# A change to a kernel

A Trainium2 kernel in raw Bass. Each change is traced through the code before it is run; then its result is given, and at the end why.

## The inputs

From the reference program:

~~~python
D_MODEL = 1024
BATCH = 1
SEQ = 256
DEPTH = 1
GRID_W = 64
CTX_LEN = 256
HEAD_DIM = 64
ROPE_THETA = 10000.0
NORM_EPS = 1e-6
F32 = jnp.float32
A_HEADS = 4
A_QK = HEAD_DIM
A_V = 2 * HEAD_DIM
A_QBLOCK = 128
B_HEADS = 4
B_DK = HEAD_DIM // 2
B_DV = HEAD_DIM
B_GATE_RANK = 16
B_GATE_TAU = 16.0
B_CHUNK = 64
C_HEADS = 4
C_DH = HEAD_DIM
NA_ROWS = 8
NA_COLS = 16
A_WIDTH = A_HEADS * A_V
B_WIDTH = B_HEADS * B_DV
C_WIDTH = C_HEADS * C_DH
MIX_WIDTH = A_WIDTH + B_WIDTH + C_WIDTH
IN_SIZES = (A_HEADS * 2 * A_QK, A_HEADS * 2 * A_QK, A_WIDTH,
            B_HEADS * B_DK, B_HEADS * B_DK, B_WIDTH, B_WIDTH, 2 * B_GATE_RANK,
            C_WIDTH, C_WIDTH, C_WIDTH)
IN_WIDTH = sum(IN_SIZES)
N_GROUPS = 4
EXPERTS_PER_GROUP = 8
N_EXPERTS = N_GROUPS * EXPERTS_PER_GROUP
TOP_K = 2
EXPERT_HIDDEN = 512
MOE_BLOCK = 128
DEPTH_2 = 2
CHUNK = 64
Q_BLOCK = 128
EPS = 1e-6
A_HEADS_2 = 8
A_NOPE = 64
A_ROPE = 32
A_VDIM = 64
A_QLORA = 256
A_KVLORA = 128
B_DIM = 64
POOL_CH = 64
def setup_inputs(seed=0):
    out = dict(first_inputs(seed))
    for name, value in second_inputs(seed + 1).items():
        if name != "x":
            out[name + "_2"] = value
    return out
def setup_inputs(seed=0):
    import zlib
    import numpy as np
    out = dict(_drawn_inputs(seed))
    spreads = {}
    factors = {'diff_sub_g': 3.909,
     'gla_b_decay': 3.305,
     'gla_norm_g': 5.83,
     'na_rel_bias': 50.343,
     'b_router_group': 7.248,
     'b_router_expert': 3.128,
     'q_norm_g_2': 3.09,
     'kv_norm_g_2': 3.105,
     'b_group_2': 8.0,
     'b_expert_2': 2.843,
     'final_g_2': 21.352,
     'pool_scale_2': 3.116}
    for name, (base, spread) in spreads.items():
        noise = np.random.default_rng([zlib.crc32(name.encode()), seed]).standard_normal(out[name].shape)
        drawn = base * np.exp(spread * noise) if base else spread * noise
        out[name] = jnp.asarray(drawn.astype(out[name].dtype))
    for name, factor in factors.items():
        out[name] = (out[name] * factor).astype(out[name].dtype)
    return out
~~~

## The kernel

This version passes the check below. Parts that the changes do not touch are left out, as marked.

~~~python
from contextlib import ExitStack
import numpy as np
import concourse.bass as bass
from concourse import mybir
F32 = mybir.dt.float32
I32 = mybir.dt.int32
ALU = mybir.AluOpType
ACT = mybir.ActivationFunctionType
AX = mybir.AxisListType.X
P = 128
D = 1024
KD = D // P
S = 256
# ... lines 14 to 123 left out
w_sel w_selg w_g w_raw w_gT w_got w_ct w_comb_sb w_up w_silu w_hid w_ht w_hsb w_y w_ysb p2_mm p2_s p2_v st_mm pool_w head_s head_v final_gain moe_mm fin_x
# ... lines 125 to 137 left out
        self.sems, self.n = sems, {name: 0 for name in sems}
# ... lines 139 to 143 left out
class Stage:
# ... lines 145 to 147 left out
        self.sems = plan.sems
    def slot(self, i, j):
        if i is None:
# ... lines 151 to 157 left out
    def landed(self, turn, i, j):
        slot = self.slot(i, j)
        if i is None:
# ... lines 161 to 165 left out
        self.sems, self.n, self.pos = sems, {"piece_used": 0, "up_used": 0}, 0
# ... lines 167 to 200 left out
def hybrid_kernel(nc, ins, out):
# ... lines 202 to 206 left out
    with ExitStack() as ctx:
        def sb(name, cols, dt=F32, rows=P):
            return ctx.enter_context(nc.sbuf_tensor(name, [rows, cols], dt))[:, :]
        sems = {name: ctx.enter_context(nc.semaphore(name)) for name in SEMS}
# ... lines 211 to 232 left out
        psum = ctx.enter_context(nc.psum_tensor("psum", [P, 8, 512], F32))
# ... lines 234 to 612 left out
        def residual_dve(dve, at, link, bank, done, gate=None, quarters=False):
            if done == "out_mm":
                at(done, 2)
            for t in range(NT):
# ... lines 617 to 622 left out
                if gate is not None:
# ... lines 624 to 640 left out
        def norm_dve(dve, at, link, scale, shift, by_partition=False):
# ... lines 642 to 648 left out
            for b in range(2):
                dve.wait_ge(*at.plus("x_T", b + 1))
                for k in (2 * b, 2 * b + 1):
                    src = ps[4 + b][:, S * (k % 2):S * (k % 2) + S]
                    if shift is None:
# ... lines 654 to 658 left out
        def norm_act(act, at, scale, shift):
            squares_act(act, at)
            for b in range(2, 4):
                act.wait_ge(*at.plus("x_T", b + 1))
                for k in (2 * b, 2 * b + 1):
                    src = ps[4 + b][:, S * (k % 2):S * (k % 2) + S]
                    ins_ = act.activation(h2T[:, k, :], src, ACT.Identity, scale=scale[:, k:k + 1],
                                          bias=0.0 if shift is None else shift[:, k, 0:1])
# ... lines 667 to 675 left out
        def idle_pe(pe, n, bank=6):
# ... lines 677 to 806 left out
        def each_round(eng, name, at, which, per_turn, round_, last_round=None, done=None, apart=0):
# ... lines 808 to 811 left out
            def one(turn, i, own):
                n = eng.snap(more)
                if last_round is None:
# ... lines 815 to 834 left out
        def experts_pe(pe, at, plan, which, part):
            route_pe(pe, at, which)
            win = windows["pe"]
            at_once = experts_of(which)
            w = W * at_once
            n_col = P // w
            wide = D // n_col
            blocks = wide // P
            stage = plan.stage(NE // at_once)
            def slot_ready(turn, i, j):
                pe.wait_ge(*stage.landed(turn, i, j))
                return slot_at(stage.slot(i, j))
            def pair_of(i, e):
                first = stage.slot(i, 2 * e)
                if i is not None:
                    return ring[:, first:first + 2, :]
                if e == 0:
                    return arena[:, 16896:16896 + 2 * SLOT].rearrange("p (u n) -> p u n", u=2)
                gate = slot_at(stage.slot(None, 2))
                return bass.AP(tensor=gate.tensor, offset=gate.offset, ap=[gate.ap[0], (20992 - 6144, 2), (1, SLOT)])
            def gather():
                for t in range(NT):
                    for j in range(n_col):
                        mm = pe.matmul(G[w * j:w * j + w, 0:wide], sel[:, t, 0:w], xn[:, t, wide * j:wide * j + wide],
                                       start=(t == 0), stop=(t == NT - 1))
                mm.then_inc(sems["w_g"], 1)
            def turn_gathered():
                for b in range(blocks):
                    mm = pe.transpose(GT[:, P * b:P * b + P], raw[:, P * b:P * b + P], ident)
                mm.then_inc(sems["w_gT"], 1)
            def chosen_rows(k, e):
                o = P * (k % blocks) + w * (k // blocks) + W * e
                return got[:, o:o + W]
            def turn_gates():
                for t in range(NT):
                    mm = pe.transpose(U[:, S + P * t:S + P * t + P], sel_gate[:, t, :], ident)
                mm.then_inc(sems["w_ct"], 1)
            def combine():
                for t in range(NT):
                    for n in range(n_col):
                        r = slice(w * n, w * n + w)
                        out_ = ps[n][:, S * t:S * t + S] if which == 1 else ps[2 * t + n]
                        mm = pe.matmul(out_, comb[r, P * t:P * t + P], y_sb[r, 0:S * at_once], start=False, stop=True,
                                       skip_group_check=True)
                return mm
            def up(turn, i):
                out_ = lambda j: U[quadrant(j), 0:2 * P].rearrange("p (u n) -> p u n", u=2)
                if which == 1:
                    for piece in range(4):
                        wt = slot_ready(turn, i, piece).rearrange("p (k u q n) -> p k u q n", k=2, u=2, q=4)
                        for kk in range(2):
                            k = 2 * piece + kk
                            for j in range(4):
                                mm = pe.matmul(out_(j), chosen_rows(k, 0), wt[:, kk, :, j, :],
                                               start=(k == 0), stop=(k == KD - 1))
                else:
                    for piece in range(4):
                        slot_ready(turn, i, piece)
                    for k in range(KD):
                        for j in range(4):
                            e, half = j // 2, j % 2
                            wt = pair_of(i, e)[:, :, S * k + P * half:S * k + P * half + P]
                            mm = pe.matmul(out_(j), chosen_rows(k, e), wt, start=(k == 0), stop=(k == KD - 1))
                mm.then_inc(sems["w_up"], 1)
            def down(turn, i):
                if which == 2:
                    pair = [slot_ready(turn, i, 4 + e).rearrange("p (k n) -> p k n", k=2) for e in range(2)]
                    for half in range(2):
                        for j in range(4):
                            n, e = j // 2, j % 2
                            src = 2 * e + half
                            mm = pe.matmul(Y[quadrant(j), :], hidT[:, W * src:W * src + W],
                                           pair[e][:, half, 512 * n:512 * n + 512], start=(half == 0), stop=(half == 1))
                for piece in range(2 if which == 1 else 0):
                    wt = slot_ready(turn, i, 4 + piece).rearrange("p (k n) -> p k n", k=2)
                    for kk in range(2):
                        k = 2 * piece + kk
                        for j in range(4):
                            mm = pe.matmul(Y[quadrant(j), 0:S], hidT[:, W * k:W * k + W], wt[:, kk, S * j:S * j + S],
                                           start=(k == 0), stop=(k == 3))
                mm.then_inc(sems["w_y"], 1)
# ... lines 916 to 926 stand in the diff
                combine()
                pe.wait_ge(sems["w_hid"], v)
                pe.transpose(U[:, 0:P], hid, ident).then_inc(sems["w_ht"], 1)
                pe.wait_ge(sems["w_raw"], v + (part + 1))
                turn_gathered()
                pe.wait_ge(sems["w_hsb"], v)
                down(turn, i)
            def done(own):
                next_extra(pe, "pe", own + 1)
                pe.wait_ge(sems["w_y"], pe.snap(win))
                pe.sem_inc(sems["piece_used"], ROUND - UP)
            v = pe.snap(win)
            pe.wait_ge(sems["w_sel"], v + (part + 1))
            gather()
            pe.wait_ge(sems["w_raw"], v + (part + 1))
            turn_gathered()
            each_round(pe, "pe", at, which, TURN, round_, done=done, apart=1)
            v = pe.snap(win)
            pe.wait_ge(sems["w_ysb"], v + (part + 1))
            pe.wait_ge(sems["w_comb_sb"], v + (part + 1))
            combine().then_inc(sems["moe_mm"], 1)
        def experts_act(act, at, which, part):
            route_act(act, at)
            win = windows["act"]
            wide = S * experts_of(which)
            def gathered(count):
                act.wait_ge(sems["w_g"], count)
                act.activation(raw[:, 0:wide], G[:, 0:wide], ACT.Copy).then_inc(sems["w_raw"], 1)
            def round_(turn, i, own, last):
                act.reg_add(win, win, 1)
                v = act.snap(win)
                act.wait_ge(sems["w_up"], v)
                act.activation(silu_sb, U[:, 0:P], ACT.Silu).then_inc(sems["w_silu"], 1)
                gathered(v + (part + 1))
                act.wait_ge(sems["w_ht"], v)
                act.activation(hidT, U[:, 0:P], ACT.Copy).then_inc(sems["w_hsb"], 1)
                act.wait_ge(sems["w_y"], v)
                act.activation(y_sb[:, 0:wide], Y[:, 0:wide], ACT.Copy).then_inc(sems["w_ysb"], 1)
            gathered(act.snap(win) + (part + 1))
            each_round(act, "act", at, which, 1, round_, done=lambda own: next_extra(act, "act", own + 1))
        def experts_dve(dve, at, link, which, part, scale, shift):
            win, currents = windows["dve"], windows["cur"]
            at_once = experts_of(which)
            w = W * at_once
            n_col = P // w
            blocks = D // n_col // P
            ids = C0["slot32"][:, 0:W]
            it = now[:, 0:4 * at_once].rearrange("p (r e) -> p r e", e=at_once)
            split = lambda x: x[:, 0:P * blocks].rearrange("p (b j s) -> p b j s", b=blocks, s=w)
            by_chunk = lambda x: x.rearrange("p (j b) -> p b j", b=blocks).unsqueeze(3).broadcast_to([P, blocks, n_col, w])
            def current(ins_):
                ins_.then_inc(sems["w_cur"], 1)
                dve.reg_add(currents, currents, 1)
                dve.wait_ge(sems["w_cur"], dve.snap(currents))
            def marks():
                for t in range(NT):
                    ins_ = dve.tensor_tensor(sel[:, t, 0:w].rearrange("p (e s) -> p e s", e=at_once),
                                             ids.unsqueeze(1).broadcast_to([P, at_once, W]),
                                             it[:, t, :].unsqueeze(2).broadcast_to([P, at_once, W]), ALU.is_equal)
                ins_.then_inc(sems["w_sel"], 1)
            def gates(count):
                dve.wait_ge(sems["w_sel"], count)
                for t in range(NT):
                    full = [P, n_col, at_once, W]
                    ins_ = dve.tensor_tensor(sel_gate[:, t, :].rearrange("p (n e s) -> p n e s", n=n_col, e=at_once),
                                             sel[:, t, 0:w].rearrange("p (e s) -> p e s", e=at_once).unsqueeze(1)
                                             .broadcast_to(full),
                                             it[:, NT + t, :].unsqueeze(1).unsqueeze(3).broadcast_to(full), ALU.mult)
                ins_.then_inc(sems["w_selg"], 1)
            def gathered(count):
                dve.wait_ge(sems["w_gT"], count)
                ins_ = dve.tensor_tensor(split(got), split(GT), by_chunk(scale), ALU.mult)
                if shift is not None:
                    current(ins_)
                    ins_ = dve.tensor_tensor(split(got), split(got), by_chunk(shift), ALU.add)
                ins_.then_inc(sems["w_got"], 1)
            def round_(turn, i, own, last):
                dve.reg_add(win, win, 1)
                v = dve.snap(win)
                dve.wait_ge(sems["w_selg"], v + part)
                if last:
                    current(dve.tensor_copy(it, ranks[:, :, bass.ds(own * at_once + at_once, at_once)]))
                else:
                    current(dve.tensor_scalar(it[:, 0:NT, :], it[:, 0:NT, :], -float(W), None, ALU.add))
                marks()
                if last:
                    next_extra(dve, "dve", own + 1)
                dve.wait_ge(sems["w_silu"], v)
# ... lines 1015 to 1017 left out
                dve.wait_ge(sems["w_ct"], v)
                gates(v + (part + 1))
                dve.wait_ge(sems["w_hsb"], v)
                dve.tensor_copy(comb, U[:, S:2 * S]).then_inc(sems["w_comb_sb"], 1)
                gathered(v + (part + 1))
# ... lines 1023 to 1026 left out
            gathered(v + (part + 1))
            dve.memset(comb, 0.0).then_inc(sems["w_comb_sb"], 1)
# ... lines 1029 to 1031 left out
            gates(v + (part + 1))
# ... lines 1033 to 1085 left out
        def second_block_pe(pe, at, plan, piece_ready):
            for layer in range(2):
# ... lines 1088 to 1095 left out
                for part in range(2):
                    for c in range(2):
                        for k in range(KD):
                            col = 256 * part + P * c
                            mm = pe.matmul(ps[4 + part][:, S * c:S * c + S], w[:, k, col:col + P], h2T[:, k, :],
# ... lines 1101 to 1106 left out
                def tokens_mm(part):
                    for t in range(NT):
                        for k in range(KD):
                            mm = pe.matmul(ps[6 + part][:, S * t:S * t + S], h2T[:, k, P * t:P * t + P],
                                           w[:, k, S * part:S * part + S], start=(k == 0), stop=(k == KD - 1))
# ... lines 1112 to 1362 left out
        def _(pool):
# ... lines 1364 to 1390 left out
            for dram, part in zip(gates_dram, (2, 5)):
                pool.dma_start(dram.rearrange("(k p) -> p k", p=P), modT[:, KD * part:KD * part + KD, 0],
# ... lines 1393 to 1422 left out
        def _(pe):
# ... lines 1424 to 1521 left out
            def part(h, d, name, a, n):
# ... lines 1523 to 1525 left out
            def blocks_mm(dst, d, key, query, s0, t0, n):
                for h in range(4):
                    mm = pe.matmul(dst(h), part(h, d, key, s0, n), part(h, d, query, t0, n), start=True, stop=True)
# ... lines 1529 to 1550 left out
            for s in range(2):
                for d in range(2):
                    for h in range(4):
                        mm = pe.matmul(ps[4 + h][:, S * s:S * s + S], part(h, d, "ctx_k", P * s, P),
                                       part(h, d, "ctx_q", 0, S), start=(d == 0), stop=(d == 1))
# ... lines 1556 to 1582 left out
        def _(act):
# ... lines 1584 to 1626 left out
            def gates():
                act.wait_ge(*at("z_bias"))
                link(act.activation(ze, ze, ACT.Exp))
                act.activation(ze, ze, ACT.Ln, bias=1.0).then_inc(sems["z_ln"], 1)
# ... lines 1631 to 1645 left out
            for n, (kind, of, what, i, who) in enumerate(UNITS):
                if kind != "X" and of != piece:
# ... lines 1648 to 1652 left out
                    if of == 5:
                        gates()
# ... lines 1655 to 1699 left out
        def _(dve):
# ... lines 1701 to 1752 left out
            def gates():
                dve.wait_ge(*at("gate_z", 2))
                for d in range(2):
                    link(dve.tensor_scalar(zg[:, d, :].rearrange("p (g n) -> p g n", g=4), psum[:, 0:4, P * d:P * d + P],
                                           PT["gla_b_decay"][:, d:d + 1], None, ALU.add))
                dve.scalar_tensor_tensor(ze, zg, -1.0, zg, ALU.mult, ALU.min).then_inc(sems["z_bias"], 1)
                dve.wait_ge(*at("z_ln"))
                link(dve.scalar_tensor_tensor(zg, zg, 0.0, ze, ALU.min, ALU.subtract))
                link(dve.tensor_scalar(zg, zg, 1.0 / 16.0, None, ALU.mult))
                for d in range(2):
                    for s in range(2):
                        ins_ = dve.tensor_tensor_scan(pre[:, d, s, :], ones[:, 0:1].broadcast_to([P, S]),
                                                      zg[:, d, S * s:S * s + S], 0.0, ALU.mult, ALU.add)
                link(ins_)
                link(dve.tensor_copy(cols[:, 0:1], pre[:, 1, 0, S - 1:S]))
                link(dve.tensor_tensor(pre[:, 1, :, :].rearrange("p s n -> p (s n)"),
                                       pre[:, 1, :, :].rearrange("p s n -> p (s n)"), zg[:, 1, :], ALU.subtract))
# ... lines 1770 to 1804 left out
            for n, (kind, of, what, i, who) in enumerate(UNITS):
                if kind != "X" and of != piece:
# ... lines 1807 to 1813 left out
                    if of == 5:
                        gates()
# ... lines 1816 to 1934 left out
~~~

## The check

Each version is built for the chip and then run in the instruction-level simulator with its race detector on. The run must end, and the outputs must be finite and agree with the reference within bounds. A version can fail by a data race, a semaphore race, a deadlock, NaN or inf, wrong values, a read of memory that it has not written, or a refusal by the build. The simulator fills memory that was never written with NaN and refuses most reads of bytes that still belong to an earlier tile.

## Change 1, to the kernel above

~~~diff
--- before.py
+++ after.py
@@ -916,11 +916,16 @@
             def round_(turn, i, own, last):
                 pe.reg_add(win, win, 1)
                 v = pe.snap(win)
-                pe.wait_ge(sems["w_comb_sb"], v + part)
-                pe.wait_ge(sems["w_selg"], v + part)
-                turn_gates()
+                def gates():
+                    pe.wait_ge(sems["w_comb_sb"], v + part)
+                    pe.wait_ge(sems["w_selg"], v + part)
+                    turn_gates()
+                if i is not None:
+                    gates()
                 pe.wait_ge(sems["w_got"], v + part)
                 up(turn, i)
+                if i is None:
+                    gates()
                 pe.wait_ge(sems["w_sel"], v + (part + 1))
                 gather()
                 pe.wait_ge(sems["w_ysb"], v + part)
~~~

### Trace

1. There is one hunk, in `round_` of `experts_pe`.
   - The waits `w_comb_sb >= v + part` and `w_selg >= v + part`, with `turn_gates()`, become a local `gates()`.
   - For `i is not None` it is called at the old place. For `i is None` it is called after `up(turn, i)` and before the `w_sel` wait and `gather()`.
   - Touched: PSUM `U` columns 256:512 (written by `turn_gates`), `U` columns 0:256 (written by `up`), `sel_gate`, `comb`, and the semaphores `w_ct`, `w_up`, `w_got`.

2. Name and scope. `gates` is defined inside PE's `round_` and closes over `v`, `part` and `turn_gates`. It is called in the same trip, so `v` is current. The `gates` of DVE is in another function. No operand changes, so nothing new needs a legality check.

3. Which trips change? `stage.slot(None, j)` and the `e == 0` arena branch of `pair_of` show that `i is None` is a real round with fixed slots. The body that makes it, in `each_round`, is left out. For integer `i` the order is as before.

4. Can the moved waits hang? Take part 0, v = 1. DVE's prologue issues `gathered(v + (part + 1))` (w_got), the memset with `w_comb_sb`, and `gates(v + (part + 1))` with `w_selg`, each bringing its count to 1. None of these waits for `w_up`, `w_silu` or `w_ct` of round 1. For a middle round v = 5, the counts of 5 come from DVE's round 4, whose order is gates, comb copy, gathered. There `w_got` comes last, so once PE has passed `w_got >= 5` both moved waits are already met. No cycle: `up` needs only `w_got` and the slots, and DVE's wait on `w_ct` is met after `turn_gates`.

5. Does the semaphore count change? `w_ct` still rises once per round, and `w_up` once. DVE waits `w_silu >= v`, then `w_ct >= v`, so each increment has the same meaning. No semaphore race follows.

6. Are `sel_gate` and `comb` safe? DVE rewrites `sel_gate` in `gates(v + (part + 1))` only after `dve.wait_ge(sems["w_ct"], v)`. It copies `comb` after `w_hsb >= v`, which follows `w_ht`, issued by PE after `combine()`. PE matmuls complete in program order, so both are held.

7. Do the has_written bits matter? `up` finishes its group, k = 0 to 7, before the transposes start. Clearing the bits of the bank leaves the data alone, and the next `up` begins with `start=(k == 0)`. Values in columns 0:256 survive.

8. Who else uses `U` at the new place? `up` ends with `mm.then_inc(sems["w_up"], 1)`. ACT then does `act.wait_ge(sems["w_up"], v)` and `act.activation(silu_sb, U[:, 0:P], ACT.Silu)`. Formerly PE's next write to `U` was `pe.transpose(U[:, 0:P], hid, ident)`, behind `w_hid >= v`. Between lay only `gather()` into `G` and `combine()` into `ps[...]`. Now two transposes into `U[:, S + P * t:...]`, columns 256:384 and 384:512, come straight after `up`.

9. Does any wait separate them from the Silu? The two waits in `gates()` were met by earlier work (step 4), and neither stands for `w_silu` or `w_hid` of this round. So ACT's read of columns 0:128 and PE's writes of columns 256:512 are unordered. The bytes differ, but `U` is addressed up to column 512 in fp32, 2 KiB, one bank of `psum [P, 8, 512]`. Both accesses cover all four quadrants. The Trainium skill's PSUM page says that a TensorE write and a ScalarE read in one bank and quadrant collide even at disjoint columns, and that guarding must go by bank.

10. Does the rest of the kernel keep that rule? DVE waits for `w_hsb`, not merely `w_ht`, before `dve.tensor_copy(comb, U[:, S:2 * S])`, which also keeps it off ACT's read of the same bank. The old order kept PE off `U` from `w_up` until `w_hid`. DVE's work after `w_silu` is in left-out lines, so it is not counted; the ACT read alone is enough.

11. Weighing: no hang, no lost count and no byte overlap is found. The first fault met is in the `i is None` round, where `w_up` releases ACT's Silu read of bank `U` while PE goes on to the gate transposes in the same bank. Nothing orders the pair. The forecast is a PSUM bank conflict reported as a data race; the doubt left is whether the detector judges this pair by bank or by bytes.

Verdict before the run: it fails with a data race (chance of passing: 14 in 100).

### Result

The version failed with a data race.

~~~text
PsumBankConflict: PSUM bank conflict (core 0): Activation READ(psum) and the earlier PE WRITE(psum) both use PSUM bank 4, partitions 0-31, and nothing orders them: the earlier instruction is PE instruction #1069 and engine Activation is only synchronized with PE instructions through #1067.
Prior Instruction I-2052 :  PE Matmult out=[dt.float32@psum_set+2432:[[4096, 128], [1, 128]]] in=[dt.float32@const0_sb_set:[[920, 128], [1, 128]], dt.float32@store_set+36992:[[47616, 128], [1, 128]]] start_tensor_calc=True stop_tensor_calc=True is_transpose=True tile_size=(128, 128) tile_position=(0, 0)  update:S[w_ct]++1
Current Instruction I-4731 : ACT Activation wait:S[w_up]>=R[Activation_Activation_window_act_snap_4728] out=[dt.float32@store_set+37664:[[47616, 128], [1, 128]]] in=[dt.float32@psum_set+2048:[[4096, 128], [1, 128]], 0, 1, 0] func=ActivationFunctionType.Silu  update:S[w_silu]++1
~~~

## Trying a fix

Steps 8 to 10 found this fault. PE instruction #1069 is the second gate transpose (`w_ct`), at offset 2432 = 2048 + 256 + 128. The Silu reads from 2048, also bank 4, and its `w_up` wait covers PE only through #1067. The gates go behind `w_hid`; `combine()` keeps a `w_comb_sb` wait before it.

~~~diff
--- before.py
+++ after.py
@@ -926,5 +926,5 @@
                 up(turn, i)
                 if i is None:
-                    gates()
+                    pe.wait_ge(sems["w_comb_sb"], v + part)
                 pe.wait_ge(sems["w_sel"], v + (part + 1))
                 gather()
@@ -932,4 +932,6 @@
                 combine()
                 pe.wait_ge(sems["w_hid"], v)
+                if i is None:
+                    gates()
                 pe.transpose(U[:, 0:P], hid, ident).then_inc(sems["w_ht"], 1)
                 pe.wait_ge(sems["w_raw"], v + (part + 1))
~~~

In the `i is None` round the gate transposes now stand where PE already waited before rewriting `U`, so the Silu, and likely DVE's read for `hid`, are over. DVE must post `w_hid` before its `w_hsb` wait, and only `gates` stands between its `w_ct` and `w_hsb` waits, so `w_hid` likely precedes `w_ct` and no cycle arises. Counts are unchanged. The risk left is a left-out line that relies on the earlier `w_ct`. Chance of passing: 87 in 100.

The patched version passed the check.

The run confirms that the conflict is gone in the simulator; the patched version was not run on a chip. The patch cures the fault. For the Silu alone a wait for `w_silu >= v` would do. It would not cover a read of `U` that DVE makes after its own `w_silu` wait. `up` also writes columns 128:256, which the Silu does not read, so DVE likely reads them for `hid`. That read, and where DVE posts `w_hid`, stand in left-out lines. Given up is the place of the transposes right after `up`, beside the Silu; the `w_comb_sb` wait inside `gates()` is now a repeat for `i is None`.

## Why change 1 failed

The rule that decides the case is the message's per-bank check, and the Trainium skill's PSUM page gives the same one: guard by bank × quadrant, not by address. Before the change, PE left `U` alone from `w_up` until its `w_hid` wait.

A chip would be harmed if the two overlap: the page measured such pairs as `PSUM_COLLISION` with wrong reads. This kernel on a chip: not run.

The trace in hindsight. The forecast was right, by the real cause. Step 9 decided it, with step 8 naming the pair; both hold. Steps 4 and 5 rest partly on left-out DVE lines, and step 3 on the left-out body of `each_round`. Step 5 is wrong that each increment has the same meaning: the counts are unchanged, but before the change `w_up >= v` also showed that the gate transposes of the round were finished, and in the `i is None` round it no longer does. The result settles the doubt in step 11: the detector judges by bank, not bytes. It also shows that the conflicting order occurs in the built program. The pass of the patched version agrees with step 10: behind `w_hid`, PE may write `U` again.

To carry over. When a PE write is moved past an increment that releases another engine's read or write, check every access so released for the same PSUM bank and quadrant, even at other columns, and find the wait that shows the access finished.
